# Early fetch and split of the last layer-0 output weight and first layer-1 input weights, with one conditioning block moved to the layer boundary

A Trainium2 kernel in Tile, reviewed for correctness before it was run.

## The reference

~~~python
import jax, jax.numpy as jnp
from jax import lax
import numpy as np
D_MODEL = 1024
BATCH = 1
SEQ = 512
DEPTH = 2
CTX_LEN = 256
GRID_W = 64
EXPAND = 2
D_INNER = EXPAND * D_MODEL
HG_KEY_DIM = 128
HG_HEADS = D_INNER // HG_KEY_DIM
HG_VAL_DIM = D_INNER // HG_HEADS
HG_CHUNK = 64
RG_BLOCK = 256
RG_HEADS = D_INNER // RG_BLOCK
RG_CONV_W = 4
RG_C = 8.0
N_HG = (DEPTH + 1) // 2
N_RG = DEPTH // 2
EPS = 1e-6
kernel_name = 'hybrid_hgrn2_rglru_prefix_dit'
F32 = jnp.float32
def _rms(x, g):
    xf = x.astype(F32)
    return xf * lax.rsqrt(jnp.mean(xf * xf, axis=-1, keepdims=True) + EPS) * g.astype(F32)
def _heads(a):
    B, T, _ = a.shape
    return a.reshape(B, T, HG_HEADS, -1).transpose(0, 2, 1, 3)
def _hgrn2_chunk_scan(q, k, logf, v, s0):
    B, H, T, K = q.shape
    V = v.shape[-1]
    n = T // HG_CHUNK
    def chunks(a):
        return a.reshape(B, H, n, HG_CHUNK, a.shape[-1]).transpose(2, 0, 1, 3, 4)
    lower_tri = jnp.tril(jnp.ones((HG_CHUNK, HG_CHUNK), dtype=bool))[:, :, None]
    def step(S, inp):
        qc, kc, gc, vc = inp
        b = jnp.cumsum(gc, axis=2)
        diff = b[:, :, :, None, :] - b[:, :, None, :, :]
        decay = jnp.exp(jnp.where(lower_tri, diff, -jnp.inf))
        scores = jnp.einsum('bhtk,bhsk,bhtsk->bhts', qc, kc, decay)
        o = (jnp.einsum('bhts,bhsv->bhtv', scores, vc)
             + jnp.einsum('bhtk,bhkv->bhtv', qc * jnp.exp(b), S))
        b_last = b[:, :, -1:, :]
        S = (jnp.exp(b_last[:, :, 0, :])[..., None] * S
             + jnp.einsum('bhsk,bhsv->bhkv', kc * jnp.exp(b_last - b), vc))
        return S, o
    S, o = lax.scan(step, s0, (chunks(q), chunks(k), chunks(logf), chunks(v)))
    o = o.transpose(1, 2, 0, 3, 4).reshape(B, H, T, V)
    return o, S
def hgrn2_mixer(h_ctx, h_lat, w_in, lb, norm_g, w_out, need_ctx):
    def prep(hh):
        q, v, zf, zb, g = jnp.split(hh @ w_in, 5, axis=-1)
        q = jax.nn.silu(q.astype(F32))
        def forget(z):
            f = lb + (1.0 - lb) * jax.nn.sigmoid(z.astype(F32))
            return _heads(jnp.log(f)), _heads(1.0 - f)
        return _heads(q), _heads(v.astype(F32)), forget(zf), forget(zb), g
    def run(q, k, logf, v, s0, reverse):
        if reverse:
            q, k, logf, v = (jnp.flip(a, axis=2) for a in (q, k, logf, v))
        o, s = _hgrn2_chunk_scan(q, k, logf, v, s0)
        if reverse:
            o = jnp.flip(o, axis=2)
        return o, s
    def readout(o, g):
        B, H, T, V = o.shape
        o = _rms(o.transpose(0, 2, 1, 3), norm_g.reshape(H, V)).reshape(B, T, H * V)
        o = o * jax.nn.silu(g.astype(F32))
        return o.astype(w_out.dtype) @ w_out
    B = h_lat.shape[0]
    s0 = jnp.zeros((B, HG_HEADS, HG_KEY_DIM, HG_VAL_DIM), F32)
    qc, vc, (gcf, kcf), (gcb, kcb), g_c = prep(h_ctx)
    ocf, sf = run(qc, kcf, gcf, vc, s0, False)
    ocb, sb = run(qc, kcb, gcb, vc, s0, True)
    ql, vl, (glf, klf), (glb, klb), g_l = prep(h_lat)
    olf, _ = run(ql, klf, glf, vl, sf, False)
    olb, _ = run(ql, klb, glb, vl, sb, True)
    y = readout(olf + olb, g_l)
    yc = readout(ocf + ocb, g_c) if need_ctx else None
    return yc, y
def _conv_centred(xb, conv_w, conv_b):
    E = xb.shape[-1]
    y = lax.conv_general_dilated(xb, conv_w[:, None, :].astype(xb.dtype), window_strides=(1,),
                                 padding=[(2, 1)], dimension_numbers=('NWC', 'WIO', 'NWC'),
                                 feature_group_count=E)
    return y + conv_b
def _linear_scan(a, u, h0):
    def combine(l, r):
        return (l[0] * r[0], r[0] * l[1] + r[1])
    A, Bv = lax.associative_scan(combine, (a, u), axis=1)
    return A * h0[:, None, :] + Bv
def rglru_mixer(h_ctx, h_lat, w_in, conv_w, conv_b, w_a, b_a, w_x, b_x, lam, w_out, need_ctx):
    B, T, _ = h_lat.shape
    rows = T // GRID_W
    h_lat = h_lat.reshape(B, rows, GRID_W, -1).transpose(0, 2, 1, 3).reshape(B, T, -1)
    def prep(hh):
        xb, g = jnp.split(hh @ w_in, 2, axis=-1)
        return _conv_centred(xb, conv_w, conv_b).astype(F32), g
    def coeffs(xb, d):
        Bq, Tq, _ = xb.shape
        xh = xb.reshape(Bq, Tq, RG_HEADS, RG_BLOCK)
        r = jax.nn.sigmoid(jnp.einsum('bthi,hij->bthj', xh, w_a[d].astype(F32)).reshape(Bq, Tq, D_INNER)
                           + b_a[d].astype(F32))
        ig = jax.nn.sigmoid(jnp.einsum('bthi,hij->bthj', xh, w_x[d].astype(F32)).reshape(Bq, Tq, D_INNER)
                            + b_x[d].astype(F32))
        log_a = -RG_C * r * jax.nn.softplus(-lam[d].astype(F32))
        a = jnp.exp(log_a)
        u = jnp.sqrt(-jnp.expm1(2.0 * log_a)) * (ig * xb)
        return a, u
    def run(a, u, h0, reverse):
        if reverse:
            a, u = jnp.flip(a, axis=1), jnp.flip(u, axis=1)
        h = _linear_scan(a, u, h0)
        last = h[:, -1]
        if reverse:
            h = jnp.flip(h, axis=1)
        return h, last
    def readout(hsum, g):
        return (hsum * jax.nn.silu(g.astype(F32))).astype(w_out.dtype) @ w_out
    h0 = jnp.zeros((B, D_INNER), F32)
    xc, g_c = prep(h_ctx)
    ycf, hf = run(*coeffs(xc, 0), h0, False)
    ycb, hb = run(*coeffs(xc, 1), h0, True)
    xl, g_l = prep(h_lat)
    ylf, _ = run(*coeffs(xl, 0), hf, False)
    ylb, _ = run(*coeffs(xl, 1), hb, True)
    y = readout(ylf + ylb, g_l)
    y = y.reshape(B, GRID_W, rows, -1).transpose(0, 2, 1, 3).reshape(B, T, -1)
    yc = readout(ycf + ycb, g_c) if need_ctx else None
    return yc, y
def setup_inputs(seed: int = 0) -> dict:
    key = jax.random.key(seed)
    ks = jax.random.split(key, 24)
    n = jax.random.normal
    D, E = D_MODEL, D_INNER
    u = jax.random.uniform(ks[21], (N_RG, 2, E), minval=0.9, maxval=0.999)
    s = u ** (1.0 / RG_C)
    return {
        'x': n(ks[0], (BATCH, SEQ, D), F32),
        'c': n(ks[1], (BATCH, D), F32),
        'ctx': n(ks[2], (BATCH, CTX_LEN, D), F32),
        'c_ctx': n(ks[3], (D,), F32),
        'ada_w': n(ks[4], (DEPTH, D, 3 * D), F32) * (0.5 * D ** -0.5),
        'ada_b': n(ks[5], (DEPTH, 3 * D), F32) * 0.02,
        'norm_g': 1.0 + 0.02 * n(ks[6], (DEPTH, D), F32),
        'final_norm_g': 1.0 + 0.02 * n(ks[7], (D,), F32),
        'hg_w_in': n(ks[8], (N_HG, D, 5 * E), F32) * D ** -0.5,
        'hg_lower_bounds': n(ks[9], (DEPTH + 1, E), F32) * 0.5,
        'hg_norm_g': 1.0 + 0.02 * n(ks[10], (N_HG, E), F32),
        'hg_w_out': n(ks[11], (N_HG, E, D), F32) * E ** -0.5,
        'rg_w_in': n(ks[12], (N_RG, D, 2 * E), F32) * D ** -0.5,
        'rg_conv_w': n(ks[13], (N_RG, RG_CONV_W, E), F32) * RG_CONV_W ** -0.5,
        'rg_conv_b': n(ks[14], (N_RG, E), F32) * 0.02,
        'rg_w_a': n(ks[15], (N_RG, 2, RG_HEADS, RG_BLOCK, RG_BLOCK), F32) * RG_BLOCK ** -0.5,
        'rg_b_a': n(ks[16], (N_RG, 2, E), F32) * 0.02,
        'rg_w_x': n(ks[17], (N_RG, 2, RG_HEADS, RG_BLOCK, RG_BLOCK), F32) * RG_BLOCK ** -0.5,
        'rg_b_x': n(ks[18], (N_RG, 2, E), F32) * 0.02,
        'rg_lambda': jnp.log(s) - jnp.log1p(-s),
        'rg_w_out': n(ks[19], (N_RG, E, D), F32) * E ** -0.5,
    }
def reference(x, c, ctx, c_ctx, ada_w, ada_b, norm_g, final_norm_g, hg_w_in, hg_lower_bounds,
              hg_norm_g, hg_w_out, rg_w_in, rg_conv_w, rg_conv_b, rg_w_a, rg_b_a, rg_w_x, rg_b_x,
              rg_lambda, rg_w_out):
    sc = jax.nn.silu(c)
    scc = jax.nn.silu(c_ctx)
    lb_all = jnp.cumsum(jax.nn.softmax(hg_lower_bounds.astype(F32), axis=0), axis=0)
    for i in range(DEPTH):
        shift, scale, gate = jnp.split(sc @ ada_w[i] + ada_b[i], 3, axis=-1)
        shift_c, scale_c, gate_c = jnp.split(scc @ ada_w[i] + ada_b[i], 3, axis=-1)
        h = (_rms(x, norm_g[i]) * (1.0 + scale[:, None]) + shift[:, None]).astype(x.dtype)
        hc = (_rms(ctx, norm_g[i]) * (1.0 + scale_c) + shift_c).astype(ctx.dtype)
        need_ctx = i < DEPTH - 1
        j = i // 2
        if i % 2 == 0:
            yc, y = hgrn2_mixer(hc, h, hg_w_in[j], lb_all[i], hg_norm_g[j], hg_w_out[j], need_ctx)
        else:
            yc, y = rglru_mixer(hc, h, rg_w_in[j], rg_conv_w[j], rg_conv_b[j], rg_w_a[j], rg_b_a[j],
                                rg_w_x[j], rg_b_x[j], rg_lambda[j], rg_w_out[j], need_ctx)
        x = (x + gate[:, None] * y).astype(x.dtype)
        if need_ctx:
            ctx = (ctx + gate_c * yc).astype(ctx.dtype)
    return _rms(x, final_norm_g).astype(x.dtype)
_drawn_inputs = setup_inputs
def setup_inputs(seed=0):
    import zlib
    import numpy as np
    out = dict(_drawn_inputs(seed))
    spreads = {}
    factors = {'norm_g': 4.749,
     'final_norm_g': 8.62,
     'hg_lower_bounds': 8.0,
     'hg_norm_g': 8.0,
     'rg_b_a': 41.837,
     'rg_b_x': 30.854,
     'rg_conv_b': 3.24}
    for name, (base, spread) in spreads.items():
        noise = np.random.default_rng([zlib.crc32(name.encode()), seed]).standard_normal(out[name].shape)
        drawn = base * np.exp(spread * noise) if base else spread * noise
        out[name] = __import__('jax').numpy.asarray(drawn.astype(out[name].dtype))
    for name, factor in factors.items():
        out[name] = (out[name] * factor).astype(out[name].dtype)
    return out
~~~

## The kernel before

This version passed the check below.

Parts that the change does not touch are left out, as marked.

~~~python
from contextlib import ExitStack
import concourse.bass as bass
import concourse.tile as tile
from concourse import mybir
F32 = mybir.dt.float32
F32R = mybir.dt.float32r
U8 = mybir.dt.uint8
AF = mybir.ActivationFunctionType
ALU = mybir.AluOpType
PSUM = bass.MemoryType.PSUM
P = 128
CTX = 256
LAT = 512
NT = CTX + LAT
HN = NT // 2
ROWS, GW = 8, 64
DK = 8
NH = 16
NC = NT // P
NLEV = 7
NM = 5
RH = 8
EPS = 1e-6
START = ("a0 r a0 a0 w0 a1 h0 h1 w1 a1 a1 a1 f00 w2 f01 f02 a1 h2 a2 f10 f12 a2 a2 a2 f20 f22 f11 f21 a2 h3 a3 "
         "f32 f31 h4 f30 a3 a3 h5 a3 f40 a3 v f41 h6 f42 f52 f51 f50 f61 f62 h7 f60 f70 f72 f71").split()
_COLS = {}
# ... lines 27 to 31 left out
NPRM = _n
NCST = P + 4
# ... lines 34 to 44 left out
def upto(main, weight):
    n = 0.0
    for w in main:
        if w is not None:
            n += w
            yield w
        elif n >= weight:
            return
class Nothing:
    def __call__(self, *a, **k):
        return self
    __getattr__ = __getitem__ = __call__
    def __iter__(self):
        return iter((self, self))
    def __enter__(self):
        return self
    def __exit__(self, *a):
        return False
class Weights:
    def __init__(self, tc, nc, raw, hi, lo, aps, plan, ahead):
        self.tc, self.nc, self.rp, self.hp, self.lp = tc, nc, raw, hi, lo
        self.aps, self.plan, self.ahead = aps, plan, ahead
        self.taken, self.presplit, self.urgent = [], True, 0
        self.nraw = self.nsplit = 0
        self.slots = {}
        self.raws, self.parts = {}, {}
    def load(self, upto):
        while self.nraw < min(upto, len(self.plan)):
            i = self.nraw
            kind, *key = self.plan[i]
            pl, tag, cols = (self.slots if kind == "ada" else {}).get(self.plan[i], (self.rp, "raw", 1024))
            t = pl.tile([P, cols], F32, name=f"raw{i}", tag=tag)[:, :1024]
            src = self.aps[kind]
# ... lines 78 to 82 left out
    def split(self, upto):
        while self.nsplit < min(upto, len(self.plan)):
# ... lines 85 to 89 left out
            hi, lo = [pl.tile([P, cols], F32R, name=f"{n}{i}", tag=tag)[:, :1024] for n, (pl, tag, cols) in
                      zip(("hi", "lo"), self.slots.get(self.plan[i], ((self.hp, "hi", 1024), (self.lp, "lo", 1024))))]
            r = self.raws.pop(i)
            with self.tc.high_priority(self.urgent):
                self.nc.scalar.activation(hi, r, AF.Copy)
                self.nc.vector.tensor_tensor(lo, r, hi.bitcast(F32), ALU.subtract)
            self.parts[i] = (hi, lo)
    def split_to(self, *key):
        if self.plan is not None:
            self.split(self.plan.index(key) + 1)
    def get(self, *key):
        i = len(self.taken)
        self.taken.append(key)
        if self.plan is None:
            return Nothing()
        assert self.plan[i] == key, (self.plan[i], key)
        self.load(i + 1)
        self.split(i + 1)
        self.load(i + self.ahead)
        if self.presplit and i + 1 < len(self.plan) and self.plan[i + 1][0] != "ada":
            self.split(i + 2)
        return (self.raws if key[0] == "ada" else self.parts).pop(i)
def run_all(gen):
    for _ in gen or ():
        pass
def interleave(main, weight, filler, total):
    done, n = 0.0, 0.0
    for w in main:
        n += w
        while filler is not None and done < total * min(1.0, n / weight):
            try:
                done += next(filler)
            except StopIteration:
                filler = None
    run_all(filler)
def build(tc, ins, out, plan):
    nc = tc.nc
    PE, V, A = nc.tensor, nc.vector, nc.scalar
    es = ExitStack()
    pool = lambda name, bufs=1, **k: es.enter_context(tc.tile_pool(name=name, bufs=bufs, **k))
# ... lines 130 to 133 left out
    def dtile(name):
        return dps.tile([P, 512], F32, name=name, tag="d")
    def atile(name):
        return aps.tile([P, 512], F32, name=name, tag="a")
    names = {"ada": "ada", "in": "hgw", "v": "hgv", "out": "hgo", "rin": "rgi", "gate": "rgg", "rout": "rgo"}
    W = Weights(tc, nc, rawp, hip, lop, {k: ins[n] for k, n in names.items()}, plan, 9)
    wget = W.get
    prm = one.tile([P, NPRM], F32, name="prm")
    nc.scalar.dma_start(prm, ins["prm"])
    cst = one.tile([P, NCST], F32, name="cst")
    nc.scalar.dma_start(cst, ins["cst"])
    masks = one.tile([P, NM, 32], U8, name="masks")
    ident, sel, ones_d, ones_v = cst[:, 0:P], cst[:, P:P + 2], cst[:, P + 2:P + 3], cst[:, P + 3:P + 4]
    x1 = one.tile([P, DK, NT], F32, name="x1")
    for k in range(DK):
        nc.sync.dma_start(x1[:, k], ins["x"][:, k])
    ones_r = one.tile([P, P], F32R, name="ones_r")
    A.activation(ones_r, ones_v.to_broadcast([P, P]), AF.Copy)
    def prm_(name, i=0, w=None):
        o, n = _COLS[name]
        return prm[:, o + i:o + i + (n if w is None else w)]
    epst = one.tile([P, 1], F32, name="epst")
    V.memset(epst, EPS)
    h_hi = one.tile([P, DK, NT], F32R, name="h_hi")
    h_lo = one.tile([P, DK, NT], F32R, name="h_lo")
    ada = [one.tile([P, 3, DK, 2], F32, name=f"ada{l}") for l in range(2)]
    amul = one.tile([P, DK, 2], F32, name="amul")
    sc = one.tile([P, DK, 32], F32, name="sc")
    V.memset(sc, 0.0)
    csig = one.tile([P, 16], F32, name="csig")
# ... lines 164 to 166 left out
    def ada_block(l, b):
        ps = atile(f"ada{l}_{b}")
        for j in range(4):
            w = wget("ada", l, b, j)
            half, part = divmod(j, 2)
            for g in range(4):
# ... lines 173 to 177 left out
        blk = blkp.tile([P, 512], F32, name=f"blk{l}_{b}", tag="blk")
# ... lines 179 to 195 left out
    def rstd_of(accs, ones, tag, parts, between=()):
        n = sum(parts)
        pc = atile(f"ms{tag}")
        for i, a in enumerate(accs):
            for c in range(n):
                PE.matmul(pc[:, c:c + 1], lhsT=a[c], rhs=ones, start=c == 0 and i == 0,
                          stop=c == n - 1 and i == len(accs) - 1, skip_group_check=True)
        r = one.tile([P, 8], F32, name=f"r{tag}", tag="rstd")
        A.activation(r[:, :n], pc[:, :n], AF.Sqrt, bias=epst, scale=1.0)
# ... lines 205 to 207 left out
        for m in parts:
# ... lines 209 to 213 left out
            c0 += m
        return outs
    def chunks(a, c):
        return [a[:, i:i + P] for i in range(c.start, c.stop, P)]
    def sumsq(accs, groups, tile_, k, c):
        i = [k in g for g in groups].index(True)
        if k == groups[i][0]:
            A.activation(accs[i][:, c], x1[:, k, c], AF.Square)
        else:
            t = tile_(f"sq{k}_{c.start}")[:, c]
            A.activation(t, x1[:, k, c], AF.Square)
            (nc.gpsimd if i == 0 and len(groups) == 3 else V).tensor_tensor(accs[i][:, c], accs[i][:, c], t, ALU.add)
    THREE = ((0, 1, 2, 3), (4, 5, 6), (7,))
    segs = (slice(0, CTX), slice(CTX, NT))
    lat = segs[1]
    def hchunk(l, k, i, rs, scr):
# ... lines 230 to 232 left out
        to, src = (lambda a: a), scr[:, c]
        if l == 0 and i == 1:
            to, src = grid, perm(src)
        A.activation(to(h_hi[:, k, c]), src, AF.Identity, scale=1.0, bias=sh)
        V.scalar_tensor_tensor(to(h_lo[:, k, c]), src, sh, to(h_hi[:, k, c].bitcast(F32)), ALU.add, ALU.subtract)
    def mm3(ps, pairs, first=True, last=True, skip=False):
        n = len(pairs)
        for i, (wh, wl, xh, xl) in enumerate(pairs):
            PE.matmul(ps, lhsT=wh, rhs=xh, start=first and i == 0, stop=False, skip_group_check=skip)
            PE.matmul(ps, lhsT=wh, rhs=xl, start=False, stop=False, skip_group_check=skip)
            PE.matmul(ps, lhsT=wl, rhs=xh, start=False, stop=last and i == n - 1, skip_group_check=skip)
    def hpairs(w, c, ks=range(DK)):
        return [(w[0][:, P * k:P * k + P], w[1][:, P * k:P * k + P], h_hi[:, k, c], h_lo[:, k, c]) for k in ks]
    l0 = ExitStack()
    p0 = lambda name, bufs=1: l0.enter_context(tc.tile_pool(name=name, bufs=bufs))
    qp, kdp, tp, ap_, sp, rp = p0("qp"), p0("kdp"), p0("tp"), p0("ap"), p0("sp"), p0("rp")
    qqp, kkp, gsp, ktp, qtp = p0("qqp", 2), p0("kkp", 2), p0("gsp", 2), p0("ktp", 3), p0("qtp", 2)
    vp, tmp = p0("vp", 3), p0("tmp", 4)
    halves = (slice(0, HN), slice(HN, NT))
    st = [{} for _ in range(NH)]
    mtmp = tmp.tile([P, HN], F32, name="mtmp", tag="tmp")[:, :32 * NM]
    nc.scalar.dma_start(mtmp, ins["msk"])
    V.tensor_copy(masks, mtmp.rearrange("p (l t) -> p l t", l=NM))
    def tmpt(name):
        return tmp.tile([P, HN], F32, name=name, tag="tmp")
    def in_evac(h, ty, half, ps):
# ... lines 259 to 266 left out
        else:
            f = s["T0"][:, ty - 1, c]
            V.tensor_scalar(f, sg, oml[:, h:h + 1], lbs[:, h:h + 1], ALU.mult, ALU.add)
            V.tensor_scalar(s["KK"][:, ty - 1, c], f, -1.0, 1.0, ALU.mult, ALU.add)
        return sigmoid
    def in_tiles(h, ty):
        s = st[h]
        if ty == 0:
            s["q"] = qp.tile([P, NT], F32, name=f"q{h}", tag="q")
        elif ty == 1:
            s["T0"] = tp.tile([P, 2, NT], F32, name=f"T0_{h}", tag="T0")
            s["KK"] = kkp.tile([P, 2, NT], F32, name=f"KK{h}", tag="KK")
        elif ty == 3:
            s["gs"] = gsp.tile([P, NT], F32, name=f"gs{h}", tag="gs")
    def in_item(h, ty):
        w = wget("in", h, ty)
        in_tiles(h, ty)
        for half, c in enumerate(halves):
            ps = dtile(f"in{h}_{ty}_{half}")[:, :HN]
            mm3(ps, hpairs(w, c, range(4)), last=False)
            yield 1960.0
            mm3(ps, hpairs(w, c, range(4, 8)), first=False)
            in_evac(h, ty, half, ps)
            yield 1960.0
    def v_item(g):
        for u in range(2):
            st[2 * g + u]["V"] = vp.tile([P, NC, P], F32, name=f"V{2 * g + u}", tag="V")
        pss = [dtile(f"v{g}_{b}") for b in range(3)]
        for part in range(2):
            whi, wlo = (w.rearrange("p (k e) -> p k e", k=4) for w in wget("v", g, part))
            for c in range(NC):
                t = slice(P * c, P * c + P)
                ps = pss[c // 2][:, 256 * (c % 2):256 * (c % 2) + 256]
                for k in range(4):
                    kk = 4 * part + k
                    for i, (xh, w) in enumerate(((h_hi, whi), (h_hi, wlo), (h_lo, whi))):
                        PE.matmul(ps, lhsT=xh[:, kk, t], rhs=w[:, k],
                                  start=part == 0 and k == 0 and i == 0 and c % 2 == 0,
                                  stop=part == 1 and k == 3 and i == 2 and c % 2 == 1, skip_group_check=True)
                if part == 1 and c % 2 == 1:
                    b = c // 2
                    src = pss[b].rearrange("p (c e) -> p c e", c=2)
                    for u in range(2):
                        A.activation(st[2 * g + u]["V"][:, 2 * b:2 * b + 2], src[:, :, P * u:P * u + P], AF.Copy)
                yield 1300.0
    def out_item(heads, accs=None, done=None):
        ws = [wget("out", h) for h in heads]
        gate = ada[0][:, 2]
        parts = segs if accs else halves
        order = [(d, i) for d in range(DK) for i in range(2)]
        for d, i in sorted(order, key=lambda x: x[1]) if accs else order:
            e = slice(P * d, P * d + P)
            c = parts[i]
            ps = dtile(f"o{heads[0]}_{d}_{i}")[:, :c.stop - c.start]
            mm3(ps, [(w[0][:, e], w[1][:, e], st[h]["r"][0][:, c], st[h]["r"][1][:, c]) for h, w in zip(heads, ws)])
            for j, g in enumerate(segs):
                a, b = max(c.start, g.start), min(c.stop, g.stop)
                if a < b:
                    xs = x1[:, d, a:b]
                    V.scalar_tensor_tensor(xs, ps[:, a - c.start:b - c.start], gate[:, d, 1 - j:2 - j], xs,
                                           ALU.mult, ALU.add)
            if accs:
                sumsq(accs, THREE, lambda n: ktp.tile([P, NT], F32, name=n, tag="kt"), d, c)
                if d == DK - 1:
                    done(i)
            yield 490.0 * len(heads)
    def gather(KK, kt, B):
        n = NT // (2 * B)
        A.activation(view(kt, 0, [[2 * B, n], [B, 2], [1, B]]), view(KK, 0, [[2 * B, n], [NT + B, 2], [1, B]]), AF.Copy)
    def prep(h):
        s = st[h]
        QQ = s["QQ"] = qqp.tile([P, 2, NT], F32, name=f"QQ{h}", tag="QQ")
        kd = s["kd"] = kdp.tile([P, NT], F32, name=f"kd{h}", tag="kd")
        kt = s["kt"] = ktp.tile([P, NT], F32, name=f"kt{h}_0", tag="kt")
        V.tensor_tensor(kd, s["KK"][:, 0], s["KK"][:, 1], ALU.add)
        gather(s["KK"], kt, 1)
        V.tensor_tensor(QQ[:, 0], s["q"], s["T0"][:, 1], ALU.mult)
        V.tensor_tensor(QQ[:, 1], s["q"], s["T0"][:, 0], ALU.mult)
    def hgrn(h, side):
        s = st[h]
        KK, QQ, kt = s["KK"], s["QQ"], s["kt"]
        At = ap_.tile([P, NC, P], F32, name=f"A{h}", tag="A")
        D = tmpt(f"D{h}").rearrange("p (c t) -> p c t", t=64)[:, :, :32]
        dg = atile(f"dg{h}")
        for c in range(NC):
            for g in range(4):
                t = slice(P * c + 32 * g, P * c + 32 * g + 32)
                PE.matmul(dg[32 * g:32 * g + 32, 32 * c:32 * c + 32], lhsT=s["kd"][:, t], rhs=s["q"][:, t],
                          start=c == 0, stop=c == NC - 1, skip_group_check=True, tile_position=(0, 32 * g))
        def products(l, kt, qt):
            B = 1 << l
            ps = atile(f"lv{h}_{l}")
            w = 64 if B == 64 else 32
            for c in range(NC):
                for g in range(P // w):
                    o = P * c + w * g
                    if qt is not None:
                        rhs = qt[:, o:o + w]
                    elif B < 32:
# ... lines 366 to 370 left out
                    PE.matmul(ps[w * g:w * g + w, w * c:w * c + w], lhsT=kt[:, o:o + w], rhs=rhs, start=c == 0,
                              stop=c == NC - 1, skip_group_check=True, tile_position=(0, w * g))
            return ps
        def scores(l, ps):
            w = 64 if l == 6 else 32
            psv = ps[:, :w * NC].rearrange("p (c t) -> p c t", c=NC)
            if l < 5:
                V.copy_predicated(D, masks[:, l][:, None, :].to_broadcast([P, NC, 32]), psv)
            else:
                for g in range(P // w):
# ... lines 381 to 387 left out
        T = s["T0"]
        waiting = None
        for l in range(NLEV):
            B = 1 << l
# ... lines 392 to 394 left out
            if first:
                qt = qtp.tile([P, NT], F32, name=f"qt{h}_{l}", tag="qt")
# ... lines 397 to 402 left out
            else:
                pss = [(waiting[0], products(*waiting))] if waiting else []
                pss.append((l, products(l, kt, None)))
                next(side, None)
                if l == 0:
                    A.activation(D, dg[:, :32 * NC].rearrange("p (c t) -> p c t", c=NC), AF.Copy)
            kv = view(KK, 0, [[2 * B, n], [NT + B, 2], [1, B]])
            V.tensor_tensor(kv, kv, view(T, 1, [[2, n], [m - 1, 2], [0, B]]), ALU.mult)
            if l < NLEV - 1:
                kt = ktp.tile([P, NT], F32, name=f"kt{h}_{l + 1}", tag="kt")
                gather(KK, kt, 2 * B)
            T2 = tp.tile([P, 2, n], F32, name=f"T{l + 1}_{h}", tag=f"T{l + 1}")
            V.tensor_tensor(T2, view(T, 0, [[m, 2], [2, n]]), view(T, 1, [[m, 2], [2, n]]), ALU.mult)
            qv = view(QQ, 0, [[2 * B, n], [NT + B, 2], [1, B]])
            V.tensor_tensor(qv, qv, view(T, m + 1, [[2, n], [-m - 1, 2], [0, B]]), ALU.mult)
            if not first:
                for x in pss:
                    scores(*x)
            T = T2
            yield 4.0 - 0.3 * l + (1.5 if l == 0 else 0)
        for dr, cs in ((0, (0, 1, 2)), (1, (0, 1)), (0, (3, 4)), (1, (3, 4, 5))):
            ps = atile(f"kT{h}_{dr}_{cs[0]}")
            for i, c in enumerate(cs):
                PE.matmul(ps[:, P * i:P * i + P], lhsT=KK[:, dr, P * c:P * c + P], rhs=ident, is_transpose=True,
                          start=i == 0, stop=i == len(cs) - 1, skip_group_check=True)
# ... lines 428 to 430 left out
        S = sp.tile([P, 2, NC - 1, P], F32, name=f"S{h}", tag="S")
        chain = {0: [0, 1, 2, 3, 4, 5], 1: [1, 0, 5, 4, 3, 2]}
        slot = {(dr, c): i for dr in chain for i, c in enumerate(chain[dr][1:])}
        for part in ((0, 3), (3, 5)):
            for dr in range(2):
# ... lines 436 to 448 left out
        if h == NH - 2:
            r_ = kkp.tile([P, 2, NT], F32R, name=f"r{h}", tag="KK")
            rhi, rlo = r_[:, 0], r_[:, 1]
        else:
            rhi, rlo = [rp.tile([P, NT], F32R, name=f"r{n}{h}", tag=f"r{n}{h % 2}") for n in ("hi", "lo")]
        s["r"] = (rhi, rlo)
        parts = halves if h < NH - 1 else segs
        pos, sqs = [], []
        for half, c_ in enumerate(parts):
            ps = atile(f"o{h}_{half}")
            cs = range(c_.start // P, c_.stop // P)
            pos.append(ps[:, :P * len(cs)])
            for i, c in enumerate(cs):
                t = slice(P * c, P * c + P)
                po = ps[:, P * i:P * i + P]
# ... lines 464 to 466 left out
                if c != 1:
                    ops.append((S[:, 1, slot[1, c]], QQ[:, 0, t]))
                for j, (a, b) in enumerate(ops):
                    PE.matmul(po, lhsT=a, rhs=b, start=i == 0 and j == 0, stop=c == cs[-1] and j == len(ops) - 1,
                              skip_group_check=True)
            sq = tmpt(f"sq{h}_{half}") if h < NH - 1 else ktp.tile([P, NT], F32, name=f"sq{h}_{half}", tag="kt")
# ... lines 473 to 475 left out
            if h < NH - 1:
                if half == 0:
                    shi, slo = [ktp.tile([P, NT], F32R, name=f"s{n}{h}", tag="kt") for n in ("hi", "lo")]
                A.activation(shi[:, c_], sq, AF.Copy)
                V.tensor_tensor(slo[:, c_], sq, shi[:, c_].bitcast(F32), ALU.subtract)
            yield 1.8
        if h < NH - 1:
            for half, c in enumerate(parts):
                pm = atile(f"pm{h}_{half}")[:, :HN]
                PE.matmul(pm, lhsT=ones_r, rhs=shi[:, c], start=True, stop=False)
                PE.matmul(pm, lhsT=ones_r, rhs=slo[:, c], start=False, stop=True)
                A.activation(sqs[half], pm, AF.Sqrt, bias=epst, scale=1.0)
            yield 0.5
        for half, c in enumerate(parts):
            g = s["gs"][:, c]
            if h < NH - 1:
                rs = sqs[half]
                V.reciprocal(rs, rs)
                V.tensor_tensor(rs, rs, pos[half], ALU.mult)
                V.tensor_tensor(rs, rs, g, ALU.mult)
            else:
                rs = g
                V.tensor_tensor(g, g, pos[half], ALU.mult)
                n = c.stop - c.start
                V.tensor_tensor(g, g, rstd_of([chunks(sqs[half], slice(0, n))], ones_v, f"v{half}", (n // P,))[0],
                                ALU.mult)
            if half == 0:
                A.activation(rhi[:, :CTX], rs[:, :CTX], AF.Copy)
                V.tensor_tensor(rlo[:, :CTX], rs[:, :CTX], rhi[:, :CTX].bitcast(F32), ALU.subtract)
            r0, r1 = [max(i - CTX, 0) // GW for i in (c.start, c.stop)]
            if r1:
                src = grid(rs[:, -GW * (r1 - r0):])
                A.activation(perm(rhi[:, CTX:])[:, r0:r1], src, AF.Copy)
                V.tensor_tensor(perm(rlo[:, CTX:])[:, r0:r1], src, perm(rhi[:, CTX:].bitcast(F32))[:, r0:r1],
                                ALU.subtract)
            yield 3.5
    HW = 1.5 + 28.0 - 6.3 + 1.5 + 3.0 + 3.6 + 0.5 + 7.0
    wide = [(qqp, "QQ", 2 * NT), (kkp, "KK", 2 * NT), (sp, "S", 2 * (NC - 1) * P), (qqp, "QQ", 2 * NT),
            (kkp, "KK", 2 * NT), (tp, "T0", 2 * NT)]
    for i in range(16):
        W.slots["ada", 0, i // 4, i % 4] = (rawp, "raw", 1024) if i in (10, 11) else wide[(i if i < 10 else i - 2) % 6]
    W.slots["v", 0, 0] = (wide[2], wide[0])
    acc0 = kdp.tile([P, NT], F32, name="acc0", tag="kd")
    for k in range(DK):
        sumsq([acc0], (range(DK),), lambda n: ktp.tile([P, NT], F32, name=n, tag="kt"), k, slice(0, NT))
    lbt = one.tile([P, 6, 16], F32, name="lbt")
    lbs, oml = lbt[:, 4], lbt[:, 5]
    l3 = prm_("hg_lb").rearrange("p (r h) -> p r h", r=3)
    V.tensor_tensor(lbt[:, 3], l3[:, 0], l3[:, 1], ALU.max)
    V.tensor_tensor(lbt[:, 3], lbt[:, 3], l3[:, 2], ALU.max)
    for r in range(3):
        V.tensor_tensor(lbt[:, r], l3[:, r], lbt[:, 3], ALU.subtract)
    A.activation(lbt[:, 0:3], lbt[:, 0:3], AF.Exp)
    V.tensor_tensor(lbt[:, 3], lbt[:, 0], lbt[:, 1], ALU.add)
    V.tensor_tensor(lbt[:, 3], lbt[:, 3], lbt[:, 2], ALU.add)
    V.reciprocal(lbt[:, 3], lbt[:, 3])
    V.tensor_tensor(lbs, lbt[:, 0], lbt[:, 3], ALU.mult)
    V.tensor_scalar(oml, lbs, -1.0, 1.0, ALU.mult, ALU.add)
    W.presplit = False
    rs0 = qp.tile([P, NT], F32, name="rs0", tag="q")
    blocks = [ada_block(0, b) for b in range(4)]
    wi, first = {}, {}
    for what, *n in START:
        n = [int(i) for i in n]
        if what == "a":
            next(blocks[n[0]])
        elif what == "r":
            pbs = rstd_of([chunks(acc0, slice(0, NT))], ones_d, "h0", (2, 4), (next(blocks[0]) for _ in range(2)))
            for i, pb in enumerate(pbs):
                A.activation(rs0[:, segs[i]], pb, AF.Copy)
        elif what == "h":
            scr = ktp.tile([P, NT], F32, name=f"scr0_{n[0]}", tag="kt")
            for i, c in enumerate(segs):
                hchunk(0, n[0], i, rs0[:, c] if n[0] else pbs[i], scr)
        elif what == "w":
            wi[n[0]] = wget("in", 0, n[0])
            first[n[0]] = [(dtile if n[0] < 2 else atile)(f"in0_{n[0]}_{half}")[:, :HN] for half in range(2)]
        elif what == "f":
            k, ty = n
            for ps, c in zip(first[ty], halves):
                mm3(ps, hpairs(wi[ty], c, [k]), first=k == 0, last=k == DK - 1)
        else:
            W.split_to("v", 0, 0)
    W.ahead, W.presplit, W.urgent = 3, True, 100
    for ty in range(3):
        in_tiles(0, ty)
        for half in range(2):
            evac = in_evac(0, ty, half, first[ty][half])
    spc = one.tile([P, 3, 32], F32, name="spc")
# ... lines 565 to 572 left out
    V.tensor_tensor(spt[:, 0], spt[:, 0], spt[:, 1], ALU.mult)
    V.tensor_tensor(spt[:, 1], spt[:, 0], spt[:, 0], ALU.mult)
    V.tensor_scalar(spt[:, 2], spt[:, 1], 2.0 / 17, 2.0 / 15, ALU.mult, ALU.add)
    for n in (13, 11, 9, 7, 5, 3, 1):
        V.tensor_tensor(spt[:, 2], spt[:, 2], spt[:, 1], ALU.mult)
        V.tensor_scalar(spt[:, 2], spt[:, 2], 2.0 / n, None, ALU.add)
    V.tensor_tensor(spt[:, 2], spt[:, 2], spt[:, 0], ALU.mult)
    V.tensor_scalar(spt[:, 3], lam, -1.0, 0.0, ALU.mult, ALU.max)
    V.tensor_tensor(spt[:, 2], spt[:, 2], spt[:, 3], ALU.add)
    V.tensor_scalar(sp8, spt[:, 2], 8.0, None, ALU.mult)
    V.tensor_scalar(spm8, spt[:, 2], -8.0, None, ALU.mult)
    V.tensor_scalar(spm16, spt[:, 2], -16.0, None, ALU.mult)
    prep(0)
    def chain_(gens):
        for g in gens:
            yield from g
    def head_in(h):
        outs = out_item((h - 3, h - 2)) if h % 2 and h >= 3 else None
        yield from in_item(h, 0)
        yield from in_item(h, 1)
        yield from in_item(h, 2)
        prep(h)
        if h % 2 == 0:
            yield from v_item(h // 2)
        if h < NH - 1:
            yield from outs or ()
            yield from in_item(h, 3)
    def extra(h):
        if h in (1, 2):
            return [ada_block(0, 3 + h)]
        return [ada_block(1, h - 10)] if h >= 10 else []
    for h in range(NH):
        if h == 0:
            fill, total = [v_item(0), in_item(0, 3), head_in(1)], 54700.0
        elif h < NH - 1:
            fill, total = [head_in(h + 1)], 45300.0 if h < NH - 2 else 23500.0
        else:
            fill, total = [in_item(h, 3), out_item((h - 3, h - 2, h - 1))], 31400.0
        side = chain_(extra(h + 1) if h < NH - 1 else [])
        interleave(hgrn(h, side), HW, chain_(fill), total)
        run_all(side)
    accs1 = [pl.tile([P, n], F32, name=f"acc1_{i}", tag=t)[:, :NT]
             for i, (pl, t, n) in enumerate(((kdp, "kd", NT), (qp, "q", NT), (sp, "S", 2 * (NC - 1) * P)))]
    rs1 = []
    def norm1(i):
        c = segs[i]
        rs1.extend(rstd_of([chunks(a, c) for a in accs1], ones_d, f"h1_{i}", ((c.stop - c.start) // P,)))
    run_all(out_item((NH - 1,), accs1, norm1))
    W.presplit = False
    wx = [wget("rin", 0, 0, e) for e in range(2)]
    first = [[(w, dtile(f"rc{e}")[:, :CTX]) for e, w in enumerate(wx)]]
    wg = wget("rin", 0, 1, 0)
    first.append([(w, (dtile if e < 2 else atile)(f"rl{e}")) for e, w in enumerate(wx + [wg])])
    scr = [ktp.tile([P, NT], F32, name=f"scr1_{k}", tag="kt") for k in range(2)]
    for i, c in enumerate(segs):
        for k in range(DK):
            hchunk(1, k, i, rs1[i], scr[k % 2])
            for w, ps in first[i]:
                mm3(ps, hpairs(w, c, [k]), first=k == 0, last=k == DK - 1)
    W.presplit = True
    l0.close()
    l1 = ExitStack()
    p1 = lambda name, bufs=1: l1.enter_context(tc.tile_pool(name=name, bufs=bufs))
    xbp, xrp, ggp, yp = p1("xbp", 2), p1("xrp"), p1("ggp", 2), p1("yp", 2)
    cp, ap1, gwp = p1("cp", 4), p1("ap1", 2), p1("gwp", 2)
    for j in range(RH):
        for jc in range(2):
            W.slots["gate", j, jc] = ((gwp, "gwh", 1024), (gwp, "gwl", 1024))
    rt = [{} for _ in range(RH)]
    gate1 = ada[1][:, 2]
    turn = {}
    def after(*names):
        stack = ExitStack()
        for n in names:
            if n in turn:
                stack.enter_context(tc.issue_after(getattr(turn[n], "ins", turn[n])))
        return stack
    def g_evac(j, e, ps):
        s = rt[j]
        if e == 0:
            s["gs"] = ggp.tile([P, 2, LAT], F32, name=f"gg{j}", tag="gg")
        with after("sqrt"):
            turn["gsig"] = A.activation(s["gs"][:, e], ps, AF.Sigmoid)
        V.tensor_tensor(s["gs"][:, e], ps, s["gs"][:, e], ALU.mult)
    def conv(j, e, i, ps):
        s = rt[j]
        if "xb" not in s:
            s["xb"] = xbp.tile([P, 2, NT], F32, name=f"xb{j}", tag="xb")
            s["xh"] = xrp.tile([P, 2, NT], F32R, name=f"xh{j}", tag="xh")
            s["xl"] = xrp.tile([P, 2, NT], F32R, name=f"xl{j}", tag="xl")
# ... lines 663 to 675 left out
        urgent.close()
    def rin(j, es):
        for x, e in es:
            w = wget("rin", j, x, e)
            for i, c in enumerate(segs):
                if x == 1 and i == 0:
                    continue
                n = c.stop - c.start
                ps = dtile(f"r{j}_{x}_{e}_{i}")[:, :n]
                mm3(ps, hpairs(w, c, range(4)), last=False)
                yield 5.1 * n
                mm3(ps, hpairs(w, c, range(4, 8)), first=False)
                if x == 1:
                    g_evac(j, e, ps)
# ... lines 690 to 692 left out
    ALL = ((1, 0), (1, 1), (0, 0), (0, 1))
    def mixer(j, groups):
        s = rt[j]
        yh = s["yh"] = yp.tile([P, 2, LAT], F32R, name=f"yh{j}", tag="yh")
        yl = s["yl"] = yp.tile([P, 2, LAT], F32R, name=f"yl{j}", tag="yl")
        comb, parts = {}, {}
        for keys in groups:
            for d, jc in keys:
                if jc not in parts:
                    parts[jc] = [w.rearrange("p (d x i e) -> p d x i e", d=2, x=2, i=2) for w in wget("gate", j, jc)]
                whi, wlo = parts[jc]
                col = 16 * d + 2 * j + jc
                R = cp.tile([P, NT], F32, name=f"R{j}_{d}_{jc}", tag="R")
                Gt = cp.tile([P, NT], F32, name=f"G{j}_{d}_{jc}", tag="G")
                T = cp.tile([P, NT], F32, name=f"T{j}_{d}_{jc}", tag="T")
                comb[d, jc] = (R, Gt, T)
                for x, (dst, b) in enumerate(((R, "b_a"), (Gt, "b_x"))):
                    for half, c in enumerate(halves):
                        ps = atile(f"gt{j}_{d}_{jc}_{x}_{half}")[:, :HN]
                        mm3(ps, [(whi[:, d, x, i], wlo[:, d, x, i], s["xh"][:, i, c], s["xl"][:, i, c])
# ... lines 713 to 718 left out
            for d, jc in keys:
                R, Gt, T = comb[d, jc]
                col = 16 * d + 2 * j + jc
                with after("sig", "gsig"):
                    A.activation(T, R, AF.Tanh, scale=sp8[:, col:col + 1])
                    A2 = ap1.tile([P, NT], F32, name=f"A{j}_{d}_{jc}", tag="A2")
# ... lines 725 to 728 left out
            for d, jc in keys:
                T = comb[d, jc][2]
# ... lines 731 to 752 left out
    def rout(j, early=400):
        s = rt[j]
        ws = [wget("rout", 2 * j + e) for e in range(2)]
        for d in range(DK):
            e = slice(P * d, P * d + P)
            ps = dtile(f"ro{j}_{d}")
            mm3(ps, [(ws[u][0][:, e], ws[u][1][:, e], s["yh"][:, u], s["yl"][:, u]) for u in range(2)])
            add_out(ps, d, early)
            yield 1300.0
# ... lines 762 to 764 left out
    g_evac(0, 0, first[1][2][1])
    run_all(rin(0, ALL[1:2]))
    for j in range(RH):
        last = j == RH - 1
        m = mixer(j, (((0, 0), (1, 0), (0, 1)), ((1, 1),)) if last else (((0, 0), (1, 0), (0, 1), (1, 1)),))
        if j < RH - 2:
            phase(m, 8.0, rin(j + 1, ALL[:2]), 10400.0)
            phase(m, 20.0, chain_([rin(j + 1, ALL[2:])] + ([rout(j - 1)] if j else [])), 26000.0 if j else 15600.0)
        elif not last:
            phase(m, 8.0, rin(j + 1, ALL[2:]), 5000.0)
            phase(m, 20.0, rout(j - 1), 10400.0)
        else:
            phase(m, 6.0, rin(j, ALL[:2]), 10400.0)
            run_all(m)
    run_all(rout(RH - 2, 0))
    j = RH - 1
    s = rt[j]
    accs2 = [cp.tile([P, NT], F32, name=f"acc2{i}", tag="R") for i in range(3)]
    ws = [wget("rout", 2 * j + e) for e in range(2)]
    def part(d, us, c):
        e = slice(P * d, P * d + P)
        return [(ws[u][0][:, e], ws[u][1][:, e], s["yh"][:, u, c], s["yl"][:, u, c]) for u in us]
    pss = []
    for d in range(DK):
        ps = (dtile if d < 4 else atile)(f"ro{j}_{d}")
        mm3(ps, part(d, (0,), slice(0, LAT)), last=d >= 5, skip=True)
# ... lines 791 to 795 left out
    fin = [[pl.tile([P, 2, NT], F32, name=f"fin{i}_{t}", tag=t)[:].rearrange("p u n -> p (u n)")[:, :4 * H]
            .rearrange("p (k n) -> p k n", k=4) for pl, t in o] for i, o in
           enumerate((((xbp, "xb"), (xbp, "xb")), ((xrp, "xh"), (xrp, "xl"))))]
    def stats(i):
        cx = slice(CTX + H * i, CTX + H * i + H)
        rsf.extend(rstd_of([chunks(a, cx) for a in accs2], ones_d, f"f{i}", (2,)))
    for i in range(2):
        c = slice(H * i, H * i + H)
        cx = slice(CTX + H * i, CTX + H * i + H)
        for d in range(DK):
# ... lines 806 to 808 left out
            sumsq(accs2, THREE, lambda n: cp.tile([P, NT], F32, name=n, tag="G"), d, cx)
            if i == 1 and d == 4:
                stats(0)
    stats(1)
    for i, rs in enumerate(rsf):
        c = slice(H * i, H * i + H)
        cx = slice(CTX + H * i, CTX + H * i + H)
        for k in range(DK):
            o = fin[i][k // 4][:, k % 4]
            V.scalar_tensor_tensor(o, x1[:, k, cx], prm_("final_g", k, 1), rs, ALU.mult, ALU.mult)
# ... lines 819 to 822 left out
    es.close()
    return W.taken
def _layout(inp):
    import numpy as np
# ... lines 827 to 831 left out
    o = {}
    o["x"] = xs.T.reshape(DK, P, NT).transpose(1, 0, 2)
    pr = {
        "c": np.stack([chan(a["c"][0]), chan(a["c_ctx"])], -1).reshape(P, 16),
# ... lines 836 to 854 left out
    o["cst"], o["msk"] = cst, msk
    w = a["ada_w"].reshape(2, DK, P, 3, 1024)
    blocks = [np.concatenate([w[:, :, :, 0, 256 * b:256 * b + 256], w[:, :, :, 1, 256 * b:256 * b + 256]], -1)
              for b in range(4)]
# ... lines 859 to 861 left out
    o["ada"] = w.transpose(0, 1, 5, 2, 4, 3, 6).reshape(2, 6, 4, P, 1024)
    w = a["hg_w_in"][0].reshape(DK, P, 5, NH, P)
    o["hgw"] = w[:, :, [0, 2, 3, 4]].transpose(3, 2, 1, 0, 4).reshape(NH, 4, P, 1024)
    w = w[:, :, 1].reshape(2, 4, P, NH // 2, 2 * P)
    o["hgv"] = w.transpose(3, 0, 2, 1, 4).reshape(NH // 2, 2, P, 1024)
    o["hgo"] = a["hg_w_out"][0].reshape(NH, P, 1024)
    w = a["rg_w_in"][0].reshape(DK, P, 2, RH, 2, P)
    o["rgi"] = w.transpose(3, 2, 4, 1, 0, 5).reshape(RH, 2, 2, P, 1024)
    w = np.stack([a["rg_w_a"][0], a["rg_w_x"][0]], 1).reshape(2, 2, RH, 2, P, 2, P)
    o["rgg"] = w.transpose(2, 5, 4, 0, 1, 3, 6).reshape(RH, 2, P, 1024)
    o["rgo"] = a["rg_w_out"][0].reshape(16, P, 1024)
    return {k: np.ascontiguousarray(v) for k, v in o.items()}
def kernel(**inputs):
    import numpy as _np
    import concourse.bacc as _bacc
    from concourse.bass_utils import run_bass_kernel_spmd as _run
    nc = _bacc.Bacc("TRN2", target_bir_lowering=False, num_devices=1, dynamic_dma_scratch_size=1024)
    arrays, ins = {}, {}
    for name, a in _layout(inputs).items():
        arrays[f"in_{name}_dram"] = a
        ins[name] = nc.dram_tensor(f"in_{name}_dram", a.shape, mybir.dt.from_np(a.dtype), kind="ExternalInput").ap()
    out = nc.dram_tensor("out_0_dram", (P, DK, LAT), F32, kind="ExternalOutput").ap()
# ... lines 884 to 888 left out
    o = o.transpose(2, 1, 0).reshape(GW, ROWS, 1024).transpose(1, 0, 2)
    return _np.ascontiguousarray(o.reshape(1, LAT, 1024))
~~~

## The change

The change shortens the boundary between the two layers. While the last HGRN head runs, the output weight of head 15 and the first three layer-1 input weights are fetched and split into high and low parts, using wide layer-0 tiles (`QQ`, `KK`, `T0`, `S`) as extra storage. The last conditioning block of layer 1 moves from head 14 to the boundary, where its matmuls fill the tensor engine while the norm statistics finish. The statistics of the context segment are also taken a little later, after the fifth output block of the latent segment.

~~~diff
--- before.py
+++ after.py
@@ -308,10 +308,15 @@
                     src = pss[b].rearrange("p (c e) -> p c e", c=2)
                     for u in range(2):
                         A.activation(st[2 * g + u]["V"][:, 2 * b:2 * b + 2], src[:, :, P * u:P * u + P], AF.Copy)
                 yield 1300.0
+    later = {}
     def out_item(heads, accs=None, done=None):
-        ws = [wget("out", h) for h in heads]
+        ws = [later.pop("out") if "out" in later else wget("out", h) for h in heads]
+        if NH - 2 in heads:
+            W.presplit = False
+            later["out"] = wget("out", NH - 1)
+            later["rin"] = [wget("rin", 0, 0, 0), wget("rin", 0, 0, 1), wget("rin", 0, 1, 0)]
         gate = ada[0][:, 2]
         parts = segs if accs else halves
         order = [(d, i) for d in range(DK) for i in range(2)]
         for d, i in sorted(order, key=lambda x: x[1]) if accs else order:
@@ -326,10 +331,10 @@
                     V.scalar_tensor_tensor(xs, ps[:, a - c.start:b - c.start], gate[:, d, 1 - j:2 - j], xs,
                                            ALU.mult, ALU.add)
             if accs:
                 sumsq(accs, THREE, lambda n: ktp.tile([P, NT], F32, name=n, tag="kt"), d, c)
-                if d == DK - 1:
-                    done(i)
+                if i and d > 3:
+                    done(d)
             yield 490.0 * len(heads)
     def gather(KK, kt, B):
         n = NT // (2 * B)
         A.activation(view(kt, 0, [[2 * B, n], [B, 2], [1, B]]), view(KK, 0, [[2 * B, n], [NT + B, 2], [1, B]]), AF.Copy)
@@ -514,8 +519,11 @@
             (kkp, "KK", 2 * NT), (tp, "T0", 2 * NT)]
     for i in range(16):
         W.slots["ada", 0, i // 4, i % 4] = (rawp, "raw", 1024) if i in (10, 11) else wide[(i if i < 10 else i - 2) % 6]
     W.slots["v", 0, 0] = (wide[2], wide[0])
+    W.slots["out", NH - 1] = (wide[0], wide[1])
+    W.slots["rin", 0, 0, 0] = (wide[5], wide[1])
+    W.slots["rin", 0, 0, 1] = (wide[2], wide[0])
     acc0 = kdp.tile([P, NT], F32, name="acc0", tag="kd")
     for k in range(DK):
         sumsq([acc0], (range(DK),), lambda n: ktp.tile([P, NT], F32, name=n, tag="kt"), k, slice(0, NT))
     lbt = one.tile([P, 6, 16], F32, name="lbt")
@@ -599,9 +607,9 @@
             yield from in_item(h, 3)
     def extra(h):
         if h in (1, 2):
             return [ada_block(0, 3 + h)]
-        return [ada_block(1, h - 10)] if h >= 10 else []
+        return [ada_block(1, h - 10)] if 10 <= h < NH - 1 else []
     for h in range(NH):
         if h == 0:
             fill, total = [v_item(0), in_item(0, 3), head_in(1)], 54700.0
         elif h < NH - 1:
@@ -611,18 +619,23 @@
         side = chain_(extra(h + 1) if h < NH - 1 else [])
         interleave(hgrn(h, side), HW, chain_(fill), total)
         run_all(side)
     accs1 = [pl.tile([P, n], F32, name=f"acc1_{i}", tag=t)[:, :NT]
-             for i, (pl, t, n) in enumerate(((kdp, "kd", NT), (qp, "q", NT), (sp, "S", 2 * (NC - 1) * P)))]
+             for i, (pl, t, n) in enumerate(((kdp, "kd", NT), (qp, "q", NT), (vp, "V", NT)))]
     rs1 = []
-    def norm1(i):
+    side = ada_block(1, 5)
+    def norm1(d):
+        if d not in (4, DK - 1):
+            return
+        i = int(d > 4)
+        for _ in range(3 * i):
+            next(side)
         c = segs[i]
-        rs1.extend(rstd_of([chunks(a, c) for a in accs1], ones_d, f"h1_{i}", ((c.stop - c.start) // P,)))
+        rs1.extend(rstd_of([chunks(a, c) for a in accs1], ones_d, f"h1_{i}", ((c.stop - c.start) // P,),
+                           (next(side) for _ in range(2 * i))))
     run_all(out_item((NH - 1,), accs1, norm1))
-    W.presplit = False
-    wx = [wget("rin", 0, 0, e) for e in range(2)]
+    *wx, wg = later.pop("rin")
     first = [[(w, dtile(f"rc{e}")[:, :CTX]) for e, w in enumerate(wx)]]
-    wg = wget("rin", 0, 1, 0)
     first.append([(w, (dtile if e < 2 else atile)(f"rl{e}")) for e, w in enumerate(wx + [wg])])
     scr = [ktp.tile([P, NT], F32, name=f"scr1_{k}", tag="kt") for k in range(2)]
     for i, c in enumerate(segs):
         for k in range(DK):
~~~

## The check

The check is the build for the chip, then a run in the instruction-level simulator with its race detector on. The run must end, and the outputs must be finite and agree with the reference within bounds. The ways it can end:

A. it passes
B. a data race: two accesses to the same memory (SBUF, PSUM or DRAM) that nothing orders, a PSUM bank conflict among them
C. a semaphore race: a wait that different increments can meet, or an increment or clear that is not ordered with a wait and can change what the wait sees
D. deadlock or hang: instructions wait on each other for ever, whether the build finds the cycle, the simulator stops, or the run times out
E. NaN or inf turns up in an output or on the way
F. wrong values: finite, but they differ from the reference by more than the check allows
G. a read of memory that was never written or still holds another tile's data, or an access out of bounds
H. the build refuses the kernel: no space, an operand or instruction that the hardware rules do not allow, or a check of the builder such as low-precision accumulation
I. the chip stops the program with an error

## The review, before the run

**Weight order.** `get` asserts `self.plan[i] == key`. The plan comes from a dry trace of the same Python, and the interleave weights do not depend on the data. The new order is out 12–15, rin 000, 001, 010, then ada 1,5. It is the same in both traces. `later.pop("out")` is reached only from `out_item((NH - 1,), ...)`. Safe.

**Conditioning block.** `extra` now stops at block 4, and `norm1` advances block 5 by 3 plus 2 steps. `START` also gives each block five steps, with two of block 0's taken through `between`. Block 5 should be part of the layer-1 gate, which is first used in `rout`. Safe.

**Statistics.** `done(4)` runs in the second segment, when the context columns of every accumulator are complete. `done(7)` covers the latent columns. `rs1` keeps its order. Safe.

**Third accumulator.** It moves to tag `V`, whose slot holds NC·P = 768 columns, equal to NT. Three buffers leave an old head's slot free. Safe.

**Borrowed slots.** Each tag must be checked against tiles that layer 0 still has to write.

First, when the borrowing happens. For h = 15 the filler is `[in_item(h, 3), out_item((h - 3, h - 2, h - 1))]` with total 31400 and `HW` = 38.8.
- `in_item` yields 4 × 1960 = 7840.
- After level 0 of `hgrn(15)`, n = 5.5 and the target is about 4451. Three steps run, so done = 5880.
- After level 1, n = 9.2 and the target is about 7445. The fourth step runs, so done = 7840.
- After level 2, n = 12.6 and the target is about 10197. `out_item` starts and makes all seven `wget` calls at once.

The splits of out 15 and the three rin weights are therefore emitted before level 3 of head 15. Setting `presplit = False` does not defer them, because `get` still calls `self.split(i + 1)`.

- `QQ`, two buffers: out 15 hi takes QQ14's slot, and rin 001 lo waits for QQ15. No later `QQ` tile exists in layer 0. No cycle.
- `KK`, two buffers: out 15 lo and rin 000 lo wait for KK15 and for `r14`. KK15 ends with the `U` matmuls that follow the transposes, and `r14` ends with the out 12–14 matmuls. Neither needs the borrowers. No cycle.
- `T0`, one buffer: in the visible code T0_15 is last needed at level 0, already passed. No later `T0` tile exists. No cycle.
- `S`, one buffer (`p0("sp")`): rin 001 hi uses `wide[2]`, which is `(sp, "S", ...)`. Head 15 has not yet reached `S = sp.tile([P, 2, NC - 1, P], ...)`, which follows all seven levels and the kT transposes.

Tiles of one tag are first written in code order, so rin 001 hi takes the only `S` slot after S14, ahead of S15. It keeps that slot until its last reader, `mm3(ps, hpairs(w, c, [k]), ...)` in the layer-1 start. Those matmuls read `h_hi`/`h_lo` of layer 1. These need the statistics of `x1` after `out_item((NH - 1,), ...)`, which needs `st[15]["r"]`. That in turn needs the output matmuls reading `S[:, 1, slot[1, c]]` of S15.

So S15 waits for rin 001 hi to be released, and rin 001 hi waits for results made from S15. Reordering other ready work cannot break this, and the split runs under `high_priority(self.urgent)` anyway. The old code used `S` for `acc1_2` only after head 15 had finished, so it had no such cycle. Moving that accumulator to `V` handles reuse after S15, but not the allocation of S15 itself.

**Races and numerics.** Dependencies are derived from tile accesses, and the arithmetic of the split is unchanged. F32R tiles in `S` and `QQ` slots already occur for `("v", 0, 0)`. All borrowed slots have at least 1024 columns.

The place that deserves the least trust is `W.slots["rin", 0, 0, 1] = (wide[2], wide[0])` together with the early `wget`.

Chances: A 6%, B 1%, C 1%, D 87%, E 0.5%, F 1%, G 1%, H 2%, I 0.5%.

Forecast: D

## The result

The version deadlocked.

~~~text
DeadlockException: Deadlock detected!
Tile lo141_12451 (needed by I-12453, InstTensorTensor from kernel.py::95) is waiting for a slot of tag 'QQ' of pool 'qqp' (bufs=2); all of that tag's slots are held by QQ15_12228, hi139_12438.
Tile S15_12711 (needed by I-12716, InstActivation from kernel.py::449) is waiting for a slot of tag 'S' of pool 'sp' (bufs=1); all of that tag's slots are held by hi141_12450.
Tile o15_0_12749 (needed by I-12750, InstMatmult from kernel.py::475) is waiting for a slot of tag 'a' of pool 'aps' (bufs=4); all of that tag's slots are held by U15_0_0_12712, U15_0_3_12737, U15_1_0_12719, U15_1_3_12742.
Tile raw145_13003 (needed by I-13004, InstDMACopy from kernel.py::80) is waiting for a slot of tag 'raw' of pool 'rawp' (bufs=3); all of that tag's slots are held by raw141_12442, raw143_12454, raw144_12460.
If the tiles on a line above must be live at the same time, raise bufs= for their tag or give some of them another tag.
  line 898, in kernel: with tile.TileContext(nc) as tc:
~~~

## The repair

A later version passed the same check. Against the failing version:

~~~diff
--- before.py
+++ after.py
@@ -241,19 +241,19 @@
             PE.matmul(ps, lhsT=wh, rhs=xh, start=first and i == 0, stop=False, skip_group_check=skip)
             PE.matmul(ps, lhsT=wh, rhs=xl, start=False, stop=False, skip_group_check=skip)
             PE.matmul(ps, lhsT=wl, rhs=xh, start=False, stop=last and i == n - 1, skip_group_check=skip)
     def hpairs(w, c, ks=range(DK)):
         return [(w[0][:, P * k:P * k + P], w[1][:, P * k:P * k + P], h_hi[:, k, c], h_lo[:, k, c]) for k in ks]
     l0 = ExitStack()
     p0 = lambda name, bufs=1: l0.enter_context(tc.tile_pool(name=name, bufs=bufs))
     qp, kdp, tp, ap_, sp, rp = p0("qp"), p0("kdp"), p0("tp"), p0("ap"), p0("sp"), p0("rp")
     qqp, kkp, gsp, ktp, qtp = p0("qqp", 2), p0("kkp", 2), p0("gsp", 2), p0("ktp", 3), p0("qtp", 2)
-    vp, tmp = p0("vp", 3), p0("tmp", 4)
+    vp, tmp, xwp = p0("vp", 3), p0("tmp", 4), p0("xwp")
     halves = (slice(0, HN), slice(HN, NT))
     st = [{} for _ in range(NH)]
     mtmp = tmp.tile([P, HN], F32, name="mtmp", tag="tmp")[:, :32 * NM]
     nc.scalar.dma_start(mtmp, ins["msk"])
     V.tensor_copy(masks, mtmp.rearrange("p (l t) -> p l t", l=NM))
     def tmpt(name):
         return tmp.tile([P, HN], F32, name=name, tag="tmp")
     def in_evac(h, ty, half, ps):
         s = st[h]
@@ -309,19 +309,19 @@
                     for u in range(2):
                         A.activation(st[2 * g + u]["V"][:, 2 * b:2 * b + 2], src[:, :, P * u:P * u + P], AF.Copy)
                 yield 1300.0
     later = {}
     def out_item(heads, accs=None, done=None):
         ws = [later.pop("out") if "out" in later else wget("out", h) for h in heads]
         if NH - 2 in heads:
             W.presplit = False
             later["out"] = wget("out", NH - 1)
-            later["rin"] = [wget("rin", 0, 0, 0), wget("rin", 0, 0, 1), wget("rin", 0, 1, 0)]
+            later["rin"] = [wget("rin", 0, 0, 0)]
         gate = ada[0][:, 2]
         parts = segs if accs else halves
         order = [(d, i) for d in range(DK) for i in range(2)]
         for d, i in sorted(order, key=lambda x: x[1]) if accs else order:
             e = slice(P * d, P * d + P)
             c = parts[i]
             ps = dtile(f"o{heads[0]}_{d}_{i}")[:, :c.stop - c.start]
             mm3(ps, [(w[0][:, e], w[1][:, e], st[h]["r"][0][:, c], st[h]["r"][1][:, c]) for h, w in zip(heads, ws)])
             for j, g in enumerate(segs):
@@ -514,19 +514,19 @@
                 V.tensor_tensor(perm(rlo[:, CTX:])[:, r0:r1], src, perm(rhi[:, CTX:].bitcast(F32))[:, r0:r1],
                                 ALU.subtract)
             yield 3.5
     HW = 1.5 + 28.0 - 6.3 + 1.5 + 3.0 + 3.6 + 0.5 + 7.0
     wide = [(qqp, "QQ", 2 * NT), (kkp, "KK", 2 * NT), (sp, "S", 2 * (NC - 1) * P), (qqp, "QQ", 2 * NT),
             (kkp, "KK", 2 * NT), (tp, "T0", 2 * NT)]
     for i in range(16):
         W.slots["ada", 0, i // 4, i % 4] = (rawp, "raw", 1024) if i in (10, 11) else wide[(i if i < 10 else i - 2) % 6]
     W.slots["v", 0, 0] = (wide[2], wide[0])
-    W.slots["out", NH - 1] = (wide[0], wide[1])
+    W.slots["out", NH - 1] = (wide[0], (xwp, "xw", 1024))
     W.slots["rin", 0, 0, 0] = (wide[5], wide[1])
     W.slots["rin", 0, 0, 1] = (wide[2], wide[0])
     acc0 = kdp.tile([P, NT], F32, name="acc0", tag="kd")
     for k in range(DK):
         sumsq([acc0], (range(DK),), lambda n: ktp.tile([P, NT], F32, name=n, tag="kt"), k, slice(0, NT))
     lbt = one.tile([P, 6, 16], F32, name="lbt")
     lbs, oml = lbt[:, 4], lbt[:, 5]
     l3 = prm_("hg_lb").rearrange("p (r h) -> p r h", r=3)
     V.tensor_tensor(lbt[:, 3], l3[:, 0], l3[:, 1], ALU.max)
@@ -616,18 +616,19 @@
             fill, total = [head_in(h + 1)], 45300.0 if h < NH - 2 else 23500.0
         else:
             fill, total = [in_item(h, 3), out_item((h - 3, h - 2, h - 1))], 31400.0
         side = chain_(extra(h + 1) if h < NH - 1 else [])
         interleave(hgrn(h, side), HW, chain_(fill), total)
         run_all(side)
     accs1 = [pl.tile([P, n], F32, name=f"acc1_{i}", tag=t)[:, :NT]
              for i, (pl, t, n) in enumerate(((kdp, "kd", NT), (qp, "q", NT), (vp, "V", NT)))]
     rs1 = []
+    later["rin"].extend(wget("rin", 0, x, e) for x, e in ((0, 1), (1, 0)))
     side = ada_block(1, 5)
     def norm1(d):
         if d not in (4, DK - 1):
             return
         i = int(d > 4)
         for _ in range(3 * i):
             next(side)
         c = segs[i]
         rs1.extend(rstd_of([chunks(a, c) for a in accs1], ones_d, f"h1_{i}", ((c.stop - c.start) // P,),
~~~

## Which parts matter

Each of these was run through the same check:

- only the part of the repair at lines 250 to 250 (from `vp, tmp = p0("vp", 3), p0("tmp", 4)`) of the failing version: deadlocked, as before
- only the part of the repair at lines 318 to 318 (from `later["rin"] = [wget("rin", 0, 0, 0), wget("rin", 0, 0, 1), wget("rin"`) of the failing version: was refused by the build ("IndexError: list index out of range /   line 897, in kernel: plan = build(Nothing(), Nothing(), Nothing(), None) /   line 777, in build: conv(0, e, i, first[i][e][1])")
- only the part of the repair at lines 625 to 625 (from `side = ada_block(1, 5)`) of the failing version: deadlocked, as before
- the repair without its part at lines 318 to 318 (from `later["rin"] = [wget("rin", 0, 0, 0), wget("rin", 0, 0, 1), wget("rin"`) of the failing version: deadlocked, as before
- the repair without its part at lines 523 to 523 (from `W.slots["out", NH - 1] = (wide[0], wide[1])`) of the failing version: passed the check
- the repair without its part at lines 625 to 625 (from `side = ada_block(1, 5)`) of the failing version: was refused by the build ("IndexError: list index out of range /   line 897, in kernel: plan = build(Nothing(), Nothing(), Nothing(), None) /   line 777, in build: conv(0, e, i, first[i][e][1])")

## Why

The fault lies in three places taken together. `out_item` calls `wget("rin", 0, 0, 1)` as soon as it is entered for heads 12 to 14. `W.slots["rin", 0, 0, 1] = (wide[2], wide[0])` puts that weight's high part into tag `S` and its low part into tag `QQ`. `S` has one slot, from `p0("sp")`, and head 15 has not yet written its own `S` tile.

The plan position can be counted. Before output weight 15 come 24 layer-0 `ada` parts, 64 `in`, 16 `v`, 15 `out` and 20 layer-1 `ada` parts, which is 139. So `hi139` belongs to `out` 15, and `hi141` and `lo141` to `rin` 0,0,1.

In code order, the `out_item` call for heads 12 to 14 first runs after level 2 of `hgrn(15)`. There `get` calls `self.split(i + 1)`, which emits `hi141_12450` and then `lo141_12451`. `S15_12711` comes later, after all seven levels and the transposes. Tiles of one tag are first written in code order, so `hi141` takes the only `S` slot once S14 is gone, and S15 queues behind it.

The cycle then closes:
- `S15` waits for `hi141` to be released.
- `hi141` has readers still to run. The first is the subtract at line 95, I-12453, which needs `lo141`. The later ones are the layer-1 matmuls.
- `lo141` waits for a `QQ` slot, and both are held by `QQ15` and `hi139`.
- `QQ15` is released after the matmuls that also read S15 (`ops.append((S[:, 1, slot[1, c]], QQ[:, 0, t]))`). `hi139` is released after `out_item((NH - 1,), ...)`, which reads head 15's result.
- Both releases therefore need S15.

The other two lines of the message follow from this. `o15_0` waits for PSUM tiles named `U15_...`. They are very likely waiting to be evacuated into S15, but those lines are left out of the listing. `raw145` waits behind `raw141`, which the blocked subtract still reads, and behind `raw143` and `raw144`. Those two are `ada` 1,5 parts, loaded ahead by `self.load(i + self.ahead)` in the early `wget` calls; they are taken for reading by `norm1`'s late `next(side)` calls.

The cure is one move made of two edits. The edit at line 318 shortens the early list to `[wget("rin", 0, 0, 0)]`. The edit at line 625 adds `later["rin"].extend(...)` after the head loop. Now `hi141` is first written after S15, and `lo141` after QQ15's last readers have been emitted, so both waits look only backwards. The order is corrected, so this is a real cure and not a silenced check.

The runs agree:
- The repair without line 318 still deadlocked.
- Line 318 alone, or the repair without line 625, left one entry in `later["rin"]`. `*wx, wg = later.pop("rin")` then made `wx` empty, which fits the `IndexError` at `first[i][e][1]`.
- Line 625 alone kept the early fetch and deadlocked.

The new `xwp` pool and the `xw` slot for `out` 15 are not part of the cure. The repair passed without the line 523 edit, which leaves `xwp` without tiles, and line 250 alone deadlocked. So the borrowed `KK` slot for `lo139` was harmless in that version.

The evidence does not settle whether `rin` 0,1,0 had to move, since it moved together with 0,0,1. It also does not settle whether giving `hi141` a slot outside `S` would be enough with the early fetch kept. By the code, QQ15's release would then no longer depend on `lo141`, but this was not run.

## On a chip

The build raises the exception, so no program reaches a chip. The cycle is a real one in the slot order and not a quirk of the checker: the hang-debugging page of the Trainium skill lists an unsatisfiable set of dependencies or semaphore waits among the usual causes of a kernel hang, and waits emitted in this order would be such a set. No chip run is shown.

## The review in hindsight

The review was right. The deciding step was to place the filler in time by arithmetic (7840 done against a target of 10197 after level 2). That put all seven `wget` calls ahead of `S = sp.tile([P, 2, NC - 1, P], ...)`. It then asked which layer-0 tile of each borrowed tag was still to be written. For `S` the answer was S15, and the tool's second line says the same: S15 waits for `hi141`.

It has one real flaw. For `QQ` it wrote "rin 001 lo waits for QQ15. No later `QQ` tile exists in layer 0. No cycle." That test judges one tag at a time. The `lo141` wait is the first line of the message and a link in the cycle. QQ15 cannot be released without S15, and `lo141` blocks the first reader of `hi141`. The review closed its cycle by the longer way, through the layer-1 matmuls and the norm statistics. That way is also in the code, so the conclusion stands, but following the releases across tags would have shown the shorter loop.

Its judgement on `KK` for `out` 15 is supported by the run that passed without the line 523 edit.

## What to carry to other kernels

When a prefetch borrows slots from another phase's tags, list for each tag the tiles that the phase has still to write after the point where the prefetch is emitted. In a tag with one slot, a borrower written before such a tile and read only after that tile's results is a deadlock. Follow the releases across tags as well, because a wait that looks harmless in its own tag can be a link in a cycle through another. If a borrowed slot is wanted, check that the fetch is emitted after the last tile that the lending phase writes into that tag, or that its readers need no result of a tile written into that tag later, and that the release it waits for needs nothing that waits for the fetch: `lo141` came after QQ15, the last layer-0 `QQ` tile, and was still a link in the cycle.
